# A change to a kernel

A Trainium2 kernel in Tile for eight cores. Each change is traced through the code before it is run; then its result is given, and at the end why.

## The inputs

From the reference program:

~~~python
D_MODEL = 2048
BATCH = 1
SEQ = 256
DEPTH = 2
EPS = 1e-6
MLA_HEADS = 8
MLA_Q_RANK = 512
MLA_KV_RANK = 256
MLA_NOPE = 128
MLA_ROPE = 64
MLA_V = 128
MLA_OUT = MLA_HEADS * MLA_V
ROPE_BASE = 10000.0
Q_BLOCK = 128
SSD_HEADS = 8
SSD_HEAD_DIM = 64
SSD_GROUPS = 2
SSD_STATE = 128
SSD_CONV = 4
SSD_CHUNK = 128
SSD_INNER = SSD_HEADS * SSD_HEAD_DIM
SSD_CONV_DIM = SSD_INNER + 2 * SSD_GROUPS * SSD_STATE
GLA_HEADS = 4
GLA_HEAD_K = 64
GLA_HEAD_V = 128
GLA_GATE_RANK = 16
GLA_GATE_TAU = 16.0
GLA_CHUNK = 64
GLA_KD = GLA_HEADS * GLA_HEAD_K
GLA_VD = GLA_HEADS * GLA_HEAD_V
D_FF = 5632
FFN_CONV = 3
D_MIX = MLA_OUT + SSD_INNER + GLA_VD
IN_SIZES = (MLA_Q_RANK, MLA_KV_RANK, MLA_ROPE,
            SSD_INNER, SSD_CONV_DIM, SSD_HEADS,
            GLA_KD, GLA_KD, GLA_VD, GLA_GATE_RANK, GLA_VD)
D_IN = MLA_Q_RANK + MLA_KV_RANK + MLA_ROPE + SSD_INNER + SSD_CONV_DIM + SSD_HEADS + 2 * GLA_KD + 2 * GLA_VD + GLA_GATE_RANK
~~~

The reference program's inputs, by name, type and shape, before any split over the cores:

~~~text
x: bfloat16 [1, 256, 2048]
attn_norm: bfloat16 [2, 2048]
w_in: bfloat16 [2, 2048, 3928]
mla_q_norm: bfloat16 [2, 512]
mla_w_uq: bfloat16 [2, 512, 1536]
mla_kv_norm: bfloat16 [2, 256]
mla_w_ukv: bfloat16 [2, 256, 2048]
ssd_conv_w: bfloat16 [2, 4, 1024]
ssd_conv_b: bfloat16 [2, 1024]
ssd_dt_bias: bfloat16 [2, 8]
ssd_a_log: bfloat16 [2, 8]
ssd_d: bfloat16 [2, 8]
ssd_norm: bfloat16 [2, 512]
gla_w_gk: bfloat16 [2, 16, 256]
gla_b_gk: bfloat16 [2, 256]
gla_norm: bfloat16 [2, 128]
w_out: bfloat16 [2, 2048, 2048]
ffn_norm: bfloat16 [2, 2048]
ffn_w_gate: bfloat16 [2, 2048, 5632]
ffn_w_up: bfloat16 [2, 2048, 5632]
ffn_dw_w: bfloat16 [2, 3, 5632]
ffn_dw_b: bfloat16 [2, 5632]
ffn_w_down: bfloat16 [2, 5632, 2048]
final_norm: bfloat16 [2048]
~~~

## The kernel

This version passes the check below. Parts that the changes do not touch are left out, as marked.

~~~python
import numpy as np
import concourse.bass as bass
from concourse import mybir
BF = mybir.dt.bfloat16
F32 = mybir.dt.float32
H = mybir.dt.float16
ACTF = mybir.ActivationFunctionType
ALU = mybir.AluOpType
AXL = mybir.AxisListType
AX = ("core_a", "core_b", "hbm")
G8 = [list(range(8))]
NEG = -1.0e30
def input_shard_spec():
    return {
        "x": (None, None, AX),
        "attn_norm": (None, AX),
        "ffn_norm": (None, AX),
        "final_norm": (AX,),
        "mla_w_uq": (None, None, AX),
        "mla_w_ukv": (None, None, AX),
        "w_out": (None, None, AX),
        "ffn_w_gate": (None, None, AX),
# ... lines 23 to 27 left out
def _consts():
# ... lines 29 to 45 left out
    MN = np.concatenate([mn, np.zeros((128, 128), np.float32), mn], axis=1)
# ... lines 47 to 61 left out
def kernel(tc, ins, outs):
# ... lines 63 to 68 left out
    V, S, P, T, SP = nc.vector, nc.scalar, nc.gpsimd, nc.tensor, nc.sync
    pid = nc.partition_id()
    from contextlib import ExitStack
    with ExitStack() as es:
# ... lines 73 to 77 left out
        BIG = {"grow": "bigA", "YC": "bigA", "DS0": "bigA", "ob0": "bigA", "DS1": "bigB", "ob1": "bigB", "garg": "bigB"}
        es.enter_context(tc.manual_schedule())
        def wk(shape, dt, name, bufs=1):
            return kp.tile(shape, dt, name=name, tag=BIG.get(name, name), bufs=bufs)
        NB = {"b": 5, "p": 1, "s": 2}
        def ps(name, dt=F32, tag="b"):
            w = 512 if dt == F32 else 1024
            return psp.tile([128, w], dt, name=name, tag=tag, bufs=NB[tag])
        def mm(out, lhsT, rhs, start, stop):
            return T.matmul(out, lhsT=lhsT, rhs=rhs, start=start, stop=stop, skip_group_check=True)
        act = S.activation
        def warm(n):
            pz = ps("pz", tag="s")
            for i in range(n):
                mm(pz[:, 0:256], identb, onesb, True, True)
        xl = wk([128, 2, 256], BF, "xl")
        SP.dma_start(xl[:], ins["x"][0].rearrange("(t p) c -> p t c", p=128))
        CA = cpool.tile([128, can.shape[1]], BF, name="CA")
        S.dma_start(CA[:], ca_d[:, :])
        identb = CA[:, 0:128]
        onesb = CA[:, 128:384]
        ga0 = cpool.tile([128, 2], BF, name="ga0")
        S.dma_start(ga0[:], ins["attn_norm"][0, :].rearrange("(j p) -> p j", p=128), allow_slow_non_contiguous=True)
        PR = wk([13, 704], BF, "PR")
        PRa = cpool.tile([12, 128], BF, name="PRa")
        PRMa = cpool.tile([128, 12], F32, name="PRMa")
        PRMn = cpool.tile([128, 4], F32, name="PRMn")
        zero2 = cpool.tile([128, 256], F32, name="zero2")
        dmy = cpool.tile([128, 1], F32, name="dmy")
        wgk = cpool.tile([128, 2, 128], BF, name="wgk")
        grow = wk([1, 2, 832], BF, "grow")
        uqt = cpool.tile([128, 5, 256], BF, name="uqt")
        kvt = cpool.tile([128, 4, 256], BF, name="kvt")
        identh_t = cpool.tile([128, 128], H, name="identh")
        identh = identh_t[:]
        onesh_t = cpool.tile([128, 128], H, name="onesh")
        onesh = onesh_t[:]
        cols = cpool.tile([128, 4], F32, name="cols")
        c16, qsc, chalf = cols[:, 0:1], cols[:, 1:2], cols[:, 2:3]
        half4 = cpool.tile([128, 4], F32, name="half4")
        PRM = cpool.tile([128, 6, 13], F32, name="PRM")
        CB = cpool.tile([128, cbn.shape[1]], BF, name="CB")
        FI = CB[:, 0:128]
# ... lines 121 to 123 left out
        MN = CB[:, 512:896]
        RP = cpool.tile([128, 256], F32, name="RP")
        rope = RP[:]
        U = cpool.tile([128, 384], H, name="U")
        U2 = cpool.tile([128, 256], H, name="U2")
        mmask = cpool.tile([128, 2], BF, name="mmask")
        spr = cpool.tile([1, 3, 2], BF, name="spr")
        sp3 = cpool.tile([128, 3, 2], F32, name="sp3")
        ngr = cpool.tile([1, 2, 128], BF, name="ngr")
        NG = cpool.tile([128, 2, 128], H, name="NG")
        gcol = cpool.tile([128, 2], F32, name="gcol")
        dgk = cpool.tile([128, 2, 4, 128], BF, name="dgk")
        wd5 = cpool.tile([128, 2048], BF, name="wd5")
        fa5 = cpool.tile([128, 256], H, name="fa5")
        dsk = cpool.tile([128, 2, 64], BF, name="dsk")
        Acol = cpool.tile([128, 2], F32, name="Acol")
# ... lines 140 to 154 left out
        def params_load0():
            P.dma_start(grow[0:1, :, 0:512], ins["mla_q_norm"][:, :].unsqueeze(0))
            P.dma_start(grow[0:1, :, 512:768], ins["mla_kv_norm"][:, :].unsqueeze(0))
# ... lines 158 to 174 left out
        def params_load2():
            d = P.dma_start
            for i, nm in enumerate(["ssd_dt_bias", "ssd_a_log", "ssd_d"]):
                d(spr[0:1, i, :], ins[nm][:, bass.ds(pid, 1)].rearrange("l o -> (l o)").unsqueeze(0), allow_slow_non_contiguous=True)
            d(ngr[0:1, :, 0:64], ins["gla_norm"][:, bass.ds((pid % 2) * 64, 64)].unsqueeze(0))
            d(ngr[0:1, :, 64:128], ins["ssd_norm"][:, bass.ds(pid * 64, 64)].unsqueeze(0))
        def params_a():
            V.tensor_copy(identh, identb)
            pgc = ps("pgc", tag="s")
            tpid = T.partition_id()
            for l in range(2):
                mm(pgc[0:104, l:l + 1], grow[0:1, l, bass.ds(tpid * 104, 104)], onesb[0:1, 0:1], True, True)
            V.tensor_copy(gcol[0:104, :], pgc[0:104, 0:2])
        def params_b():
            psr = ps("psr", tag="s")
            mm(psr[:, 0:6], onesb[0:1, 0:128], spr[0:1, :, :].rearrange("o a b -> o (a b)"), True, True)
            V.tensor_copy(sp3[:].rearrange("p a b -> p (a b)"), psr[:, 0:6])
            ppa = ps("ppa", BF, tag="s")
            T.transpose(ppa[:, 0:12], PRa[0:12, :], identb[0:12, 0:12])
            V.tensor_copy(PRMa[:], ppa[:, 0:12])
            V.tensor_scalar(PRMn[:, 0:2], PRMa[:, 10:12], 0.5, None, op0=ALU.mult)
            V.tensor_scalar(PRMn[:, 2:4], PRMa[:, 8:10], -1.0, None, op0=ALU.mult)
            for k in range(4):
                V.tensor_scalar(dgk[:, 0, k, :], identb, PRMa[:, k:k + 1], None, op0=ALU.mult)
        def params_c():
            ppr = ps("ppr", BF, tag="s")
            for m in range(6):
                n = 128 if m < 5 else 64
                T.transpose(ppr[0:n, 14 * m:14 * m + 13], PR[0:13, 128 * m:128 * m + n], identb[0:13, 0:13])
            pv6 = ppr[:, 0:84].rearrange("p (m c) -> p m c", c=14)
            V.tensor_copy(PRM[:, 0:5, :], pv6[:, 0:5, 0:13])
            V.tensor_copy(PRM[0:64, 5, :], pv6[0:64, 5, 0:13])
            for l in range(2):
                V.tensor_scalar(dsk[64:128, l, :], identb[64:128, 64:128], sp3[64:128, 2, l:l + 1], None, op0=ALU.mult)
        def params_d():
            for k in range(4):
                V.tensor_scalar(dgk[:, 1, k, :], identb, PRMa[:, 4 + k:5 + k], None, op0=ALU.mult)
        def params_n():
            png = ps("png", tag="s")
            mm(png[:, 0:256], onesb[0:1, 0:128], ngr[0:1, :, :].rearrange("o a b -> o (a b)"), True, True)
            V.tensor_copy(NG[:].rearrange("p a b -> p (a b)"), png[:, 0:256])
        def params_u():
            V.tensor_copy(U[:, 0:128], m01)
            V.memset(U[:, 128:384], 1.0)
            for h in range(2):
                V.tensor_copy(U2[:, 128 * h:128 * h + 128], m01)
        hold_on = [None]
        def hold(inst):
            hold_on[0] = inst
        def ld(out, in_, **kw):
            d = SP.dma_start(out, in_, **kw)
            if hold_on[0] is not None:
                tc.add_manual_dep(d.ins, hold_on[0].ins.name, mybir.DependencyInfo(mybir.DependencyClass.Sync, mybir.DependencyReason.DATA), reason="loads stand back for an exchange")
                hold_on[0] = None
        def emit(gen, n=None):
            k = 0
            while n is None or k < n:
                if next(gen, None) is None:
                    return
                k += 1
        def load_mla(l):
            uq, kv = uqt, kvt
            for h in range(2):
                SP.dma_start(uq[0:104, 2 * h:2 * h + 2, 0:192], ins["mla_w_uq"][l, 208 * h:208 * h + 208, :].rearrange("(s p) n -> p s n", p=104))
            SP.dma_start(uq[0:96, 4, 0:192], ins["mla_w_uq"][l, 416:512, :])
            SP.dma_start(kv[96:104, 0, :], ins["mla_w_ukv"][l, 0:8, :])
            SP.dma_start(kv[0:104, 1:3, :], ins["mla_w_ukv"][l, 8:216, :].rearrange("(s p) n -> p s n", p=104))
            SP.dma_start(kv[0:40, 3, :], ins["mla_w_ukv"][l, 216:256, :])
            return uq, kv
        def alloc_win():
            return (wpool.tile([128, 2, 8, 512], BF, name="w1", tag="w1", bufs=1),
                    wpool.tile([128, 2, 8, 129], BF, name="w2", tag="w2", bufs=1))
        def load_win(l, w1, w2, names, j):
            wi = ins["w_in"]
            segs = {
                "3": [(w1, 384, pid * 104, 104), (w1, 488, 3400, 16)],
                "v": [(w2, 0, pid * 64 + 2888, 64), (w2, 64, (pid + 1 - (pid % 2) * 2) * 64 + 2888, 64), (w2, 128, pid + 2368, 1)],
                "2": [(w1, 256, pid * 64 + 1856, 64), (w1, 320, pid * 64 + 1344, 64)],
                "0": [(w1, 0, (pid // 2) * 64 + 2376, 64), (w1, 64, (pid // 2) * 64 + 2632, 64)],
                "1": [(w1, 128, pid * 64 + 3416, 64), (w1, 192, pid * 64 + 832, 64)],
            }
            for nm in names:
                for (wt, o, c0, n) in segs[nm]:
                    cols = slice(c0, c0 + n) if isinstance(c0, int) else bass.ds(c0, n)
                    ld(wt[:, j, :, o:o + n], wi[l, :, cols].rearrange("(r j p) n -> j p r n", j=2, p=128)[j], allow_slow_non_contiguous=n == 1)
        def load_wout(l):
            wo = wpool.tile([128, 16, 256], BF, name="wo", tag="wo", bufs=1)
            src = ins["w_out"]
            for h in range(2):
                SP.dma_start(wo[0:64, 4 * h:4 * h + 4, :], src[l, 1536 + 256 * h:1792 + 256 * h, :].rearrange("(r p) n -> p r n", p=64))
                SP.dma_start(wo[64:128, 4 * h:4 * h + 4, :], src[l, 1024 + 256 * h:1280 + 256 * h, :].rearrange("(r p) n -> p r n", p=64))
            for h in range(4):
                SP.dma_start(wo[:, 8 + 2 * h:10 + 2 * h, :], src[l, 256 * h:256 * h + 256, :].rearrange("(r p) n -> p r n", p=128))
            return wo
        def mla_rot():
            V.tensor_scalar(uqt[0:104, :, 192:224], uqt[0:104, :, 160:192], -1.0, None, op0=ALU.mult)
            V.tensor_copy(uqt[0:104, :, 224:256], uqt[0:104, :, 128:160])
        def alloc_gu():
            return [wpool.tile([128, 4, 1408], BF, name="gu%d" % q, tag="gu%d" % q, bufs=1) for q in range(4)]
        def load_gu(l, gu, q):
            for r in range(4 * (q % 2), 4 * (q % 2) + 4):
                j = q // 2
                k0 = 256 * r + 128 * j
                gt = gu[q]
                for h in range(2):
                    ld(gt[:, r % 4, 352 * h:352 * h + 352], ins["ffn_w_gate"][l, k0:k0 + 128, 352 * h:352 * h + 352])
                    yield 1
                for h in range(2):
                    ld(gt[:, r % 4, 768 + 320 * h:1088 + 320 * h], ins["ffn_w_up"][l, k0:k0 + 128, 320 * h:320 * h + 320])
                    yield 1
                if r % 4 == 3:
                    h = r // 4
                    ld(gt[:, :, 704:768], ins["ffn_w_up"][l, 1024 * h:1024 * h + 1024, 640:704].rearrange("(r j p) n -> j p r n", j=2, p=128)[j])
                    yield 1
        def load_down(l):
            wd = [wpool.tile([128, 2048], BF, name="wd%d" % m, tag="wd%d" % m, bufs=1) for m in range(5)] + [wd5]
            for m in [5, 0, 1, 2, 3, 4]:
                n = 128 if m < 5 else 64
                for h in range(4):
                    ld(wd[m][0:n, 512 * h:512 * h + 512], ins["ffn_w_down"][l, 128 * m:128 * m + n, 512 * h:512 * h + 512])
            return wd
        X0 = [rpool.tile([128, 8, 256], H, name="X0%d" % j) for j in range(2)]
        X1 = [rpool.tile([128, 8, 256], H, name="X1%d" % j) for j in range(2)]
        SS0 = rpool.tile([128, 8, 4], F32, name="SS0")
        SS1 = rpool.tile([128, 8, 4], F32, name="SS1")
        MR = rpool.tile([128, 8, 256], H, name="MR")
        SSM = rpool.tile([128, 8, 4], F32, name="SSM")
        BC = rpool.tile([128, 8, 256], H, name="BC")
        YB = rpool.tile([128, 8, 256], H, name="YB")
        YA = rpool.tile([128, 8, 256], H, name="YA")
        SSY = rpool.tile([128, 8, 2], F32, name="SSY")
        DR = [YA, YB]
        recv = X0 + X1 + [SS0, SS1, MR, SSM, BC, YB, YA, SSY]
        NS = 40
        cc = es.enter_context(tc.collective(replica_groups=G8, shared_outs=[t[:] for t in recv], sems=NS))
        sems = list(cc.sems)
        def ag(out, in_, pat="R p f -> S p R f", how="repeat"):
            sem = sems.pop(0)
            inc = cc.remote_dma_broadcast_einops(out, in_, remote_sem=sem, **{how: pat})
            cc.wait_inc(sem, 16, acquire=[out])
        def sums(sq):
            pss = ps("pss", tag="s")
            for t in range(2):
                mm(pss[:, t:t + 1], sq[:, 128 * t:128 * t + 128], onesb[:, 0:1], True, True)
            return pss
        def send_x(Xb, j, xcol, gcl, defer=False):
            xp = wk([128, 256], H, "xp%d" % j)
            xi = V.tensor_scalar(xp[:], xcol, gcl, None, op0=ALU.mult)
            if defer and j == 1:
                hold(xi)
            ag(Xb[j][:], xp[:])
            sq = wk([128, 256], BF, "sq%d" % j)
            act(sq[:], xcol, ACTF.Square)
            return sq if defer else sums(sq)
        def last_t(j, xp):
            pt = ps("pt", H, tag="p")
            for t in range(2):
                T.transpose(pt[:, 128 * t:128 * t + 128], xp[:, 128 * t:128 * t + 128], identh)
            return pt
        def send_ss(SSb, pss_list):
            ssl = wk([128, 4], F32, "ssl")
            for j in range(2):
                V.tensor_copy(ssl[:, 2 * j:2 * j + 2], pss_list[j][:, 0:2])
            ag(SSb[:], ssl[:])
        def rstd(dst, src, scale, name):
            n = src.shape[-1]
            ve = wk([128, 4], F32, "ve" + name)
            V.tensor_scalar(ve[:, 0:n], src, scale, 1e-6, op0=ALU.mult, op1=ALU.add)
            P.tensor_tensor(dst, ve[:, 0:n], half4[:, 0:n], op=ALU.pow)
        def bcast_tok(rs, cols=(0, 1), tag="s"):
            dg = wk([128, 2, 128], H, "dg")
            for t in range(2):
                V.tensor_scalar(dg[:, t, :], identh, rs[:, cols[t]:cols[t] + 1], None, op0=ALU.mult)
            pb = ps("pb", tag=tag)
            mm(pb[:, 0:256], onesh, dg[:].rearrange("p a b -> p (a b)"), True, True)
            return pb
        def bcast_sb(rs, name, cols=(0, 1), dt=F32):
            pb = bcast_tok(rs, cols)
            rb = wk([128, 256], dt, name)
            act(rb[:], pb[:, 0:256], ACTF.Copy)
            return rb
        def rs_from(SSb, nm):
            ss = wk([128, 2], F32, "ss" + nm)
            V.tensor_reduce(ss[:], SSb[:].rearrange("p r (j t) -> p t r j", j=2), axis=AXL.XY, op=ALU.add)
            rs = wk([128, 2], F32, "rs" + nm)
            rstd(rs[:], ss[:], 1.0 / 2048, nm)
            return rs
# ... lines 362 to 384 left out
        wo = load_wout(0)
        gu = alloc_gu()
        emit(load_gu(0, gu, 0))
        emit(load_gu(0, gu, 1))
        g2, g3 = load_gu(0, gu, 2), load_gu(0, gu, 3)
        emit(g2, 8)
        u2 = wk([128, 260], H, "u2")
# ... lines 392 to 399 left out
        adt = wk([128, 4], F32, "adt")
        V.memset(adt[:], 0.0)
        params_a()
        def alloc_P():
            return [ps("P%d" % i) for i in range(4)] + [ps("P1x", tag="p")]
        def proj_j(nm, j):
            P3, PV, P0, P2, P1 = PT
            if nm == "v":
                for t in range(2):
                    for r in range(8):
                        mm(PV[:, 129 * t:129 * t + 129], X0[j][:, r, 128 * t:128 * t + 128], w2[:, j, r, :], j == 0 and r == 0 and t == 0, j == 1 and r == 7)
                return
            Pt, c0, n = {"3": (P3, 384, 120), "0": (P0, 0, 128), "2": (P2, 256, 128), "1": (P1, 128, 128)}[nm]
            for r in range(8):
                mm(Pt[0:n, 0:256], w1[:, j, r, c0:c0 + n], X0[j][:, r, :], j == 0 and r == 0, j == 1 and r == 7)
        PT = alloc_P()
        warm(14)
        for l in range(2):
            P3, PV, P0, P2, P1 = PT
            def proj(nm, l):
                for j in range(2) if l == 0 else (1,):
                    proj_j(nm, j)
# ... lines 422 to 438 left out
            for t in range(2):
                mm(pm[:, 2 * t:2 * t + 2], sq3[0:104, 128 * t:128 * t + 128], mmask[0:104, :], True, True)
            proj("v", l)
            ssm = wk([128, 2, 2], F32, "ssm")
            V.tensor_tensor(ssm[:], pm[:, 0:4].rearrange("p (t c) -> p t c", t=2), rs2[:].unsqueeze(2).to_broadcast([128, 2, 2]), op=ALU.mult)
            ag(SSM[:], ssm[:].rearrange("p t c -> p (t c)"))
            if l == 0:
                params_b()
            pg = ps("pg")
            mm(pg[:, 0:256], wgk[0:120, l, :], t3[0:120, :], True, True)
            gax = wk([128, 256], F32, "gax")
            act(gax[:], pg[:, 0:256], ACTF.Softplus, bias=PRMn[:, 2 + l:3 + l], scale=-1.0)
            dt = wk([128, 2], F32, "dt")
            for t in range(2):
                act(dt[:, t:t + 1], PV[:, 129 * t + 128:129 * t + 129], ACTF.Softplus, bias=sp3[:, 0, l:l + 1], scale=rs[:, t:t + 1])
            act(dmy[:], half4[:, 0:1], ACTF.Exp)
            if l == 0:
                act(Acol[:], sp3[:, 1, :], ACTF.Exp)
            vt = wk([128, 2, 128], H, "vt")
            for t in range(2):
                act(vt[:, t, :], PV[:, 129 * t:129 * t + 128], ACTF.Copy, scale=rs[:, t:t + 1])
            proj("2", l)
            gsc = wk([128, 256], F32, "gsc")
            V.tensor_tensor_scan(gsc[:], gax[:], zero2[:], 0.0, op0=ALU.add, op1=ALU.add)
            sg = wk([128, 256], F32, "sg")
            V.tensor_scalar(sg[:], gsc[:], c16, None, op0=ALU.mult)
            V.tensor_tensor(u2[:, 3:259], P2[:, 0:256], rb[:], op=ALU.mult)
            V.tensor_scalar(adt[:, 0:2], dt[:], Acol[:, l:l + 1], -1.0, op0=ALU.mult, op1=ALU.mult)
            V.tensor_copy(adt[:, 3:4], adt[:, 0:1])
            hl = wk([128, 2, 4], H, "hl")
            V.tensor_copy(hl[:, 0, :], adt[:])
            V.tensor_tensor(hl[:, 1, :], adt[:], hl[:, 0, :], op=ALU.subtract)
            qk = wk([128, 256], H, "qk")
            if l == 1:
                proj("0", l)
                V.scalar_tensor_tensor(qk[:], P0[:, 0:256], qsc, rb[:], op0=ALU.mult, op1=ALU.mult)
            garg = wk([128, 4, 256], F32, "garg")
            def garg_b(i):
                n, w = [(2, 128), (4, 64), (8, 32)][i]
                sgv = sg[:].rearrange("p (c w) -> p c w", w=w)
                V.tensor_tensor(garg[:, 1 + i, :].rearrange("p (c w) -> p c w", w=w), sgv, sgv[:, :, w // 2 - 1:w // 2].to_broadcast([128, n, w]), op=ALU.subtract)
            V.tensor_scalar(garg[:, 0, :], sg[:], sg[:, 127:128], 0.0, op0=ALU.subtract, op1=ALU.min)
            if l == 0:
                mla_rot()
                params_u()
                params_c()
            garg_b(0)
            pc = ps("pc")
            for k in range(4):
                mm(pc[:, 0:256], dgk[:, l, k, :], u2[:, k:k + 256], k == 0, k == 3)
            hth = wk([128, 256], F32, "hth")
            hti = act(hth[:], pc[:, 0:256], ACTF.Tanh, bias=PRMn[:, l:l + 1], scale=0.5)
            hx = wk([128, 256], F32, "hx")
            V.tensor_scalar(hx[:], pc[:, 0:256], 0.5, PRMn[:, l:l + 1], op0=ALU.mult, op1=ALU.add)
            bcx = wk([128, 256], H, "bcx")
            bci = V.scalar_tensor_tensor(bcx[:], hth[:], 1.0, hx[:], op0=ALU.add, op1=ALU.mult)
            if l == 1:
                hold(bci)
                emit(g0)
                wo = load_wout(1)
                g1 = load_gu(1, gu, 1)
                emit(g1, 9)
            ag(BC[0:64], bcx[0:64, :])
            sm4 = wk([128, 4], F32, "sm4")
            V.tensor_reduce(sm4[:], SSM[:].rearrange("p r c -> p c r"), axis=AXL.X, op=ALU.add)
            smv = sm4[:].rearrange("p (t c) -> p c t", t=2)
            V.tensor_scalar(smv[:, 0, :], smv[:, 0, :], 0.5, None, op0=ALU.mult)
            rm = wk([128, 4], F32, "rm")
            rstd(rm[:], sm4[:], 1.0 / 256, "m")
            pk2 = ps("pk2")
            mm(pk2[:, 0:256], selrot[0:104, :], MR[0:104, 7, :], True, True)
            pq2 = ps("pq2")
            for s in range(5):
# ... lines 512 to 516 left out
            V.tensor_tensor(tk[:], pk2[:, 0:256], rope, op=ALU.mult)
            tq = wk([128, 256], H, "tq")
            V.tensor_tensor(tq[:], pq2[:, 0:256], rope, op=ALU.mult)
            garg_b(1)
            garg_b(2)
            V.tensor_scalar(garg[:, 1:3, :], garg[:, 1:3, :], 0.0, None, op0=ALU.min)
            dgm = wk([128, 2, 128], H, "dg")
            for t in range(2):
                V.tensor_scalar(dgm[:, t, :], identh, rm[:, 2 * t + 1:2 * t + 2], None, op0=ALU.mult)
            V.tensor_scalar(garg[:, 3, :], garg[:, 3, :], 40.0, None, op0=ALU.min)
            pq = ps("pq")
            for s in range(5):
                mm(pq[:, 0:256], uq[0:104, s, 0:128], MR[0:104, s, :], s == 0, s == 4)
            prk = ps("prk", tag="s")
            mm(prk[:, 0:256], onesh, dgm[:].rearrange("p a b -> p (a b)"), True, True)
            rkb = wk([128, 256], F32, "rkb")
            act(rkb[:], prk[:, 0:256], ACTF.Copy)
            qn = wk([128, 256], H, "qn")
            act(qn[:], pq[:, 0:256], ACTF.Copy)
            pf = ps("pf")
            mm(pf[:, 0:256], FI, tk[:], True, True)
# ... lines 538 to 572 left out
            gk = wk([128, 4, 256], BF, "gk")
            def gate_qk():
                V.tensor_tensor(gk[0:64], ge[64:128], qk[64:128, :].unsqueeze(1).to_broadcast([64, 4, 256]), op=ALU.mult)
                V.tensor_tensor(gq[0:64], ge[0:64], qk[0:64, :].unsqueeze(1).to_broadcast([64, 4, 256]), op=ALU.mult)
            if l == 1:
                gate_qk()
            for t in range(2):
                n = 128 * (t + 1)
                psq = ps("psq")
                mm(psq[:, 0:n], qn[:, 128 * t:128 * t + 128], kn[:, 0:n], True, False)
                mm(psq[:, 0:n], tq[:, 128 * t:128 * t + 128], kd[:, 0:n], False, False)
                mm(psq[:, n - 128:n], identb, mlaneg, False, True)
                psqs.append(psq)
            def mla_max():
                ppl, dql = [], []
                for t in range(2):
                    n = 128 * (t + 1)
                    psq = psqs[t]
                    V.tensor_reduce(mx[:, t:t + 1], psq[:, 0:n], axis=AXL.X, op=ALU.max)
                    V.tensor_scalar(nb[:, t:t + 1], mx[:, t:t + 1], rqc[:, 2 * t:2 * t + 1], -1.0, op0=ALU.mult, op1=ALU.mult)
                    pp = wk([128, 256], H, "pp%d" % t)
                    act(pp[:, 0:n], psq[:, 0:n], ACTF.Exp, bias=nb[:, t:t + 1], scale=rqc[:, 2 * t:2 * t + 1], accum_out=sme[:, t:t + 1])
                    ppl.append(pp)
                return ppl, dql
            if l == 0:
                ppl, dql = mla_max()
                proj("0", l)
                V.scalar_tensor_tensor(qk[:], P0[:, 0:256], qsc, rb[:], op0=ALU.mult, op1=ALU.mult)
                params_n()
            pv = ps("pv")
            for t in range(2):
                for s in range(4):
                    mm(pv[:, 128 * t:128 * t + 128], MR[0:104, 4 + s, 128 * t:128 * t + 128], kv[0:104, s, 128:256], s == 0 and t == 0, s == 3)
            vm = wk([128, 2, 128], H, "vm")
            for t in range(2):
                act(vm[:, t, :], pv[:, 128 * t:128 * t + 128], ACTF.Copy, scale=rm[:, 2 * t + 1:2 * t + 2])
            psc = ps("psc", tag="s")
            goff = T.partition_id() // 4 * 2
            for i in range(2):
                mm(psc[:, 0:256], BC[0:64, bass.ds(goff + i, 1), 0:128].rearrange("p a f -> p (a f)"),
                   BC[0:64, bass.ds(goff + 4 + i, 1), :].rearrange("p a f -> p (a f)"), i == 0, False)
            for i in range(2):
                mm(psc[:, 256:384], BC[0:64, bass.ds(goff + i, 1), 128:256].rearrange("p a f -> p (a f)"),
                   BC[0:64, bass.ds(goff + 4 + i, 1), 128:256].rearrange("p a f -> p (a f)"), False, i == 1)
            proj("1", l)
            if l == 0:
                gate_qk()
            else:
                ppl, dql = mla_max()
            sT = wk([128, 384], BF, "sT")
            V.tensor_tensor(sT[:], psc[:, 0:384], dec[:], op=ALU.mult)
            rz = wk([128, 256], F32, "rz")
            V.scalar_tensor_tensor(rz[:], P1[:, 0:256], 0.5, rb[:], op0=ALU.mult, op1=ALU.mult)
            trz = wk([128, 256], F32, "trz")
            act(trz[:], rz[:], ACTF.Tanh)
            psd = ps("psd")
            mm(psd[:, 0:256], zw[0:64, :], gq[0:64, 0, :], True, False)
            mm(psd[:, 256:384], gk[0:64, 0, 0:128], gq[0:64, 0, 128:256], False, False)
            for c in range(2):
# ... lines 632 to 641 left out
            at = wk([128, 3, 128], H, "at")
            act(at[:, 1, :], psd[:, 256:384], ACTF.Copy)
            for c in range(2):
                V.tensor_tensor(at[:, 2 * c, :], psd[:, 128 * c:128 * c + 128], m01, op=ALU.mult)
            srz = wk([128, 256], F32, "srz")
            V.scalar_tensor_tensor(srz[:], trz[:], 1.0, rz[:], op0=ALU.add, op1=ALU.mult)
            py = ps("py")
            mm(py[64:128, 0:256], xdt[:, 0, :], sT[:, 0:256], True, False)
            mm(py[64:128, 0:256], dsk[64:128, l, :], bcx[64:128, :], False, False)
            mm(py[64:128, 128:256], xdt[:, 1, :], sT[:, 256:384], False, True)
            y2 = wk([128, 256], F32, "y2")
            V.tensor_tensor(y2[64:128, :], py[64:128, 0:256], srz[64:128, :], op=ALU.mult)
            ysq = wk([128, 256], BF, "ysq")
            act(ysq[64:128, :], y2[64:128, :], ACTF.Square)
            po = ps("po")
            mm(po[:, 0:256], vt[:, 0, :], at[:, 0:2, :].rearrange("p a b -> p (a b)"), True, False)
            mm(po[:, 128:256], vt[:, 1, :], at[:, 2, :], False, True)
            gsq = wk([128, 256], BF, "gsq")
            act(gsq[:], po[:, 0:256], ACTF.Square)
# ... lines 661 to 667 left out
            V.tensor_copy(ssy[:], pys[:, 0:2])
            ag(SSY[:], ssy[:])
            gr2 = wk([128, 2], F32, "gr2")
            rstd(gr2[:], pn[:, 0:2], 1.0 / 128, "g")
            warm(6)
            for t in range(2):
                V.reciprocal(rcp[:, t:t + 1], sme[:, t:t + 1])
                dq = wk([128, 128], H, "dq%d" % t)
                V.tensor_scalar(dq[:], identh, rcp[:, t:t + 1], None, op0=ALU.mult)
                dql.append(dq)
            ptp = ps("ptp")
            for t in range(2):
# ... lines 680 to 682 left out
            pT = wk([128, 3, 128], H, "pT")
            act(pT[:].rearrange("p a b -> p (a b)"), ptp[:, 0:384], ACTF.Copy)
            po2 = ps("po2")
            mm(po2[:, 0:256], vm[:, 0, :], pT[:, 0:2, :].rearrange("p a b -> p (a b)"), True, False)
            mm(po2[:, 128:256], vm[:, 1, :], pT[:, 2, :], False, True)
            Y1 = wk([128, 256], H, "Y1")
            act(Y1[:], po2[:, 0:256], ACTF.Copy)
            warm(6)
            V.tensor_tensor(y2[0:64, :], po[0:64, 0:256], srz[0:64, :], op=ALU.mult)
            sy = wk([128, 2], F32, "sy")
            V.tensor_reduce(sy[:], SSY[:].rearrange("p r t -> p t r"), axis=AXL.X, op=ALU.add)
            ry = wk([128, 2], F32, "ry")
            rstd(ry[:], sy[:], 1.0 / 512, "y")
# ... lines 696 to 698 left out
            for (lo, hi, rr, nm) in [(0, 64, gr2, "dg"), (64, 128, ry, "dgy")]:
# ... lines 700 to 702 left out
                mm(pnb[lo:hi, 0:256], NG[:, l, lo:hi], dgn[:].rearrange("p a b -> p (a b)"), True, True)
            hold(V.tensor_tensor(Y2[:], y2[:], pnb[:, 0:256], op=ALU.mult))
            if l == 0:
                emit(g2)
                emit(g3, 6)
            else:
                emit(g1)
                g2, g3 = load_gu(1, gu, 2), load_gu(1, gu, 3)
            ag(YB[:], Y2[:])
            pw = [ps("pw%d" % j) for j in range(2)]
            for j in range(2):
                for r in range(8):
                    mm(pw[j][:, 0:256], wo[:, 8 + r, 128 * j:128 * j + 128], YA[:, r, :], r == 0, False)
            x1 = [None, None]
            sqs = []
# ... lines 718 to 728 left out
            if l == 0:
                w1n, w2n = alloc_win()
                load_win(1, w1n, w2n, "320v1", 0)
                load_mla(1)
            PG = [ps("pgu%d" % m, tag="b" if m < 5 else "p") for m in range(6)]
            def ffn_mm(m, j):
                if m < 5:
                    for gi in range(2):
                        for r in range(8):
                            st = j == 0 and r == 0 and gi == 0
                            mm(PG[m][:, 256 * gi:256 * gi + 256], gu[j * 2 + r // 4][:, r % 4, 768 * gi + 128 * m:768 * gi + 128 * m + 128], X1[j][:, r, :], st, j == 1 and r == 7)
                else:
                    for r in range(8):
                        mm(PG[m][:, 0:256], gu[j * 2 + r // 4][:, r % 4, 640:768], X1[j][:, r, :], j == 0 and r == 0, j == 1 and r == 7)
# ... lines 743 to 748 left out
            def ffn_tail(pend):
                m, n, ut, fs = pend
                a = wk([128, 256], H, "fa%d" % m) if m < 5 else fa5
                V.tensor_tensor(a[0:n, :], ut[0:n, :], fs[0:n, :], op=ALU.mult)
                acts[m] = a
# ... lines 754 to 773 left out
            DS = [wk([128, 8, 256], H, "DS%d" % j) for j in range(2)]
            x2 = [None, None]
            pss = []
            def gnext(j):
                return PRM[:, j, 9:10] if l == 0 else PRM[:, j, 12:13]
            MO = [5, 0, 1, 2, 3, 4]
            def down_mm(pd, j, i, ms):
                for h in range(2):
                    c = 2 * (2 * i + h) + j
                    for m in ms:
                        mm(pd[:, 256 * h:256 * h + 256], wd[m][:, 128 * c:128 * c + 128], acts[m][:], m == 5 and h == 0, m == 4)
            sq2, xps = [None, None], [None, None]
            def reduce_x2(j):
                pu = ps("pu", tag="s")
                for r in range(8):
                    mm(pu[:, 0:256], identh, DR[j][:, r, :], r == 0, r == 7)
                x2[j] = wk([128, 256], F32, "xa%d" % j)
                V.tensor_tensor(x2[j][:], pu[:, 0:256], x1[j][:], op=ALU.add)
                sq = wk([128, 256], BF, "sq%d" % j)
                act(sq[:], x2[j][:], ACTF.Square)
                xp = wk([128, 256], H, "xp%d" % j)
                xi = V.tensor_scalar(xp[:], x2[j][:], gnext(j), None, op0=ALU.mult)
                if l == 0 and j == 1:
                    hold(xi)
                sq2[j], xps[j] = sq, xp
            def finish_x2(j):
                if l == 0:
                    ag(X0[j][:], xps[j][:])
                else:
                    pt = last_t(j, xps[j])
                    xt = wk([128, 256], H, "xt%d" % j)
                    if j == 0:
                        act(xt[:], pt[:, 0:256], ACTF.Copy)
                    else:
                        V.tensor_copy(xt[:], pt[:, 0:256])
                    ag(X0[j][:], xt[:])
            for j in range(2):
# ... lines 811 to 832 left out
                        finish_x2(0)
                if l == 0 and j == 0:
                    hold(di)
                    load_win(1, w1n, w2n, "320", 1)
                ag(DR[j][:], DS[j][:], pat="R p S f -> S p R f", how="rearrange")
            if l == 0:
                pss0 = sums(sq2[0])
                params_d()
                mla_rot()
                act(dmy[:], half4[:, 0:1], ACTF.Softplus)
                w1, w2 = w1n, w2n
                PT = alloc_P()
# ... lines 845 to 847 left out
            else:
                reduce_x2(0)
                finish_x2(0)
                pss0 = sums(sq2[0])
                warm(6)
            reduce_x2(1)
            if l == 0:
                gu = alloc_gu()
                load_win(1, w1n, w2n, "v1", 1)
                g0 = load_gu(1, gu, 0)
                emit(g0, 6)
            send_ss(SS0, [pss0, sums(sq2[1])])
            finish_x2(1)
            if l == 0:
# ... lines 862 to 877 left out
~~~

## The check

Each version is built for the chip and then run in the instruction-level simulator with its race detector on. The run must end, and the outputs must be finite and agree with the reference within bounds. A version can fail by a data race, a semaphore race, a deadlock, NaN or inf, wrong values, a read of memory that it has not written, or a refusal by the build. The simulator fills memory that was never written with NaN and refuses most reads of bytes that still belong to an earlier tile. Tile gives a tile its slot at its first write; tiles of one tag take their slots in the order in which the code first writes them, while other ready work may be reordered; a deadlock over slots is found when the kernel is built.

## Change 1, to the kernel above

~~~diff
--- before.py
+++ after.py
@@ -448,63 +448,64 @@
             mm(pg[:, 0:256], wgk[0:120, l, :], t3[0:120, :], True, True)
             gax = wk([128, 256], F32, "gax")
             act(gax[:], pg[:, 0:256], ACTF.Softplus, bias=PRMn[:, 2 + l:3 + l], scale=-1.0)
+            act(gax[:], gax[:], ACTF.Copy, scale=c16)
             dt = wk([128, 2], F32, "dt")
             for t in range(2):
                 act(dt[:, t:t + 1], PV[:, 129 * t + 128:129 * t + 129], ACTF.Softplus, bias=sp3[:, 0, l:l + 1], scale=rs[:, t:t + 1])
             act(dmy[:], half4[:, 0:1], ACTF.Exp)
             if l == 0:
                 act(Acol[:], sp3[:, 1, :], ACTF.Exp)
-            vt = wk([128, 2, 128], H, "vt")
-            for t in range(2):
-                act(vt[:, t, :], PV[:, 129 * t:129 * t + 128], ACTF.Copy, scale=rs[:, t:t + 1])
+                act(Acol[:], Acol[:], ACTF.Copy, scale=-1.0)
+            act(adt[:, 0:2], dt[:], ACTF.Copy, scale=Acol[:, l:l + 1])
+            act(adt[:, 3:4], dt[:, 0:1], ACTF.Copy, scale=Acol[:, l:l + 1])
+            hl = wk([128, 2, 4], H, "hl")
+            act(hl[:, 0, :], adt[:], ACTF.Copy)
             proj("2", l)
-            gsc = wk([128, 256], F32, "gsc")
-            V.tensor_tensor_scan(gsc[:], gax[:], zero2[:], 0.0, op0=ALU.add, op1=ALU.add)
+            u2i = V.tensor_tensor(u2[:, 3:259], P2[:, 0:256], rb[:], op=ALU.mult)
             sg = wk([128, 256], F32, "sg")
-            V.tensor_scalar(sg[:], gsc[:], c16, None, op0=ALU.mult)
-            V.tensor_tensor(u2[:, 3:259], P2[:, 0:256], rb[:], op=ALU.mult)
-            V.tensor_scalar(adt[:, 0:2], dt[:], Acol[:, l:l + 1], -1.0, op0=ALU.mult, op1=ALU.mult)
-            V.tensor_copy(adt[:, 3:4], adt[:, 0:1])
-            hl = wk([128, 2, 4], H, "hl")
-            V.tensor_copy(hl[:, 0, :], adt[:])
-            V.tensor_tensor(hl[:, 1, :], adt[:], hl[:, 0, :], op=ALU.subtract)
+            V.tensor_tensor_scan(sg[:], gax[:], zero2[:], 0.0, op0=ALU.add, op1=ALU.add)
             qk = wk([128, 256], H, "qk")
             if l == 1:
                 proj("0", l)
-                V.scalar_tensor_tensor(qk[:], P0[:, 0:256], qsc, rb[:], op0=ALU.mult, op1=ALU.mult)
             garg = wk([128, 4, 256], F32, "garg")
             def garg_b(i):
                 n, w = [(2, 128), (4, 64), (8, 32)][i]
                 sgv = sg[:].rearrange("p (c w) -> p c w", w=w)
                 V.tensor_tensor(garg[:, 1 + i, :].rearrange("p (c w) -> p c w", w=w), sgv, sgv[:, :, w // 2 - 1:w // 2].to_broadcast([128, n, w]), op=ALU.subtract)
             V.tensor_scalar(garg[:, 0, :], sg[:], sg[:, 127:128], 0.0, op0=ALU.subtract, op1=ALU.min)
-            if l == 0:
-                mla_rot()
-                params_u()
-                params_c()
-            garg_b(0)
+            V.tensor_tensor(hl[:, 1, :], adt[:], hl[:, 0, :], op=ALU.subtract)
             pc = ps("pc")
             for k in range(4):
                 mm(pc[:, 0:256], dgk[:, l, k, :], u2[:, k:k + 256], k == 0, k == 3)
             hth = wk([128, 256], F32, "hth")
-            hti = act(hth[:], pc[:, 0:256], ACTF.Tanh, bias=PRMn[:, l:l + 1], scale=0.5)
+            act(hth[:], pc[:, 0:256], ACTF.Tanh, bias=PRMn[:, l:l + 1], scale=0.5)
             hx = wk([128, 256], F32, "hx")
-            V.tensor_scalar(hx[:], pc[:, 0:256], 0.5, PRMn[:, l:l + 1], op0=ALU.mult, op1=ALU.add)
-            bcx = wk([128, 256], H, "bcx")
-            bci = V.scalar_tensor_tensor(bcx[:], hth[:], 1.0, hx[:], op0=ALU.add, op1=ALU.mult)
-            if l == 1:
-                hold(bci)
-                emit(g0)
-                wo = load_wout(1)
-                g1 = load_gu(1, gu, 1)
-                emit(g1, 9)
-            ag(BC[0:64], bcx[0:64, :])
+            act(hx[:], pc[:, 0:256], ACTF.Identity, bias=PRMn[:, l:l + 1], scale=0.5)
+            vt = wk([128, 2, 128], H, "vt")
+            for t in range(2):
+                act(vt[:, t, :], PV[:, 129 * t:129 * t + 128], ACTF.Copy, scale=rs[:, t:t + 1])
             sm4 = wk([128, 4], F32, "sm4")
             V.tensor_reduce(sm4[:], SSM[:].rearrange("p r c -> p c r"), axis=AXL.X, op=ALU.add)
             smv = sm4[:].rearrange("p (t c) -> p c t", t=2)
             V.tensor_scalar(smv[:, 0, :], smv[:, 0, :], 0.5, None, op0=ALU.mult)
             rm = wk([128, 4], F32, "rm")
             rstd(rm[:], sm4[:], 1.0 / 256, "m")
+            if l == 0:
+                mla_rot()
+                params_u()
+            else:
+                V.scalar_tensor_tensor(qk[:], P0[:, 0:256], qsc, rb[:], op0=ALU.mult, op1=ALU.mult)
+            garg_b(0)
+            garg_b(1)
+            bcx = wk([128, 256], H, "bcx")
+            bci = V.scalar_tensor_tensor(bcx[:], hth[:], 1.0, hx[:], op0=ALU.add, op1=ALU.mult)
+            if l == 1:
+                hold(bci)
+                wo = load_wout(1)
+                g1, g2 = load_gu(1, gu, 1), load_gu(1, gu, 2)
+                emit(g1)
+                emit(g2, 4)
+            ag(BC[0:64], bcx[0:64, :])
             pk2 = ps("pk2")
             mm(pk2[:, 0:256], selrot[0:104, :], MR[0:104, 7, :], True, True)
             pq2 = ps("pq2")
@@ -517,7 +518,6 @@
             V.tensor_tensor(tk[:], pk2[:, 0:256], rope, op=ALU.mult)
             tq = wk([128, 256], H, "tq")
             V.tensor_tensor(tq[:], pq2[:, 0:256], rope, op=ALU.mult)
-            garg_b(1)
             garg_b(2)
             V.tensor_scalar(garg[:, 1:3, :], garg[:, 1:3, :], 0.0, None, op0=ALU.min)
             dgm = wk([128, 2, 128], H, "dg")
@@ -527,6 +527,8 @@
             pq = ps("pq")
             for s in range(5):
                 mm(pq[:, 0:256], uq[0:104, s, 0:128], MR[0:104, s, :], s == 0, s == 4)
+            if l == 0:
+                proj("0", l)
             prk = ps("prk", tag="s")
             mm(prk[:, 0:256], onesh, dgm[:].rearrange("p a b -> p (a b)"), True, True)
             rkb = wk([128, 256], F32, "rkb")
@@ -574,8 +576,9 @@
             def gate_qk():
                 V.tensor_tensor(gk[0:64], ge[64:128], qk[64:128, :].unsqueeze(1).to_broadcast([64, 4, 256]), op=ALU.mult)
                 V.tensor_tensor(gq[0:64], ge[0:64], qk[0:64, :].unsqueeze(1).to_broadcast([64, 4, 256]), op=ALU.mult)
-            if l == 1:
-                gate_qk()
+            if l == 0:
+                V.scalar_tensor_tensor(qk[:], P0[:, 0:256], qsc, rb[:], op0=ALU.mult, op1=ALU.mult)
+            gate_qk()
             for t in range(2):
                 n = 128 * (t + 1)
                 psq = ps("psq")
@@ -595,17 +598,11 @@
                     ppl.append(pp)
                 return ppl, dql
             if l == 0:
-                ppl, dql = mla_max()
-                proj("0", l)
-                V.scalar_tensor_tensor(qk[:], P0[:, 0:256], qsc, rb[:], op0=ALU.mult, op1=ALU.mult)
-                params_n()
+                proj("1", l)
             pv = ps("pv")
             for t in range(2):
                 for s in range(4):
                     mm(pv[:, 128 * t:128 * t + 128], MR[0:104, 4 + s, 128 * t:128 * t + 128], kv[0:104, s, 128:256], s == 0 and t == 0, s == 3)
-            vm = wk([128, 2, 128], H, "vm")
-            for t in range(2):
-                act(vm[:, t, :], pv[:, 128 * t:128 * t + 128], ACTF.Copy, scale=rm[:, 2 * t + 1:2 * t + 2])
             psc = ps("psc", tag="s")
             goff = T.partition_id() // 4 * 2
             for i in range(2):
@@ -614,17 +611,15 @@
             for i in range(2):
                 mm(psc[:, 256:384], BC[0:64, bass.ds(goff + i, 1), 128:256].rearrange("p a f -> p (a f)"),
                    BC[0:64, bass.ds(goff + 4 + i, 1), 128:256].rearrange("p a f -> p (a f)"), False, i == 1)
-            proj("1", l)
-            if l == 0:
-                gate_qk()
-            else:
-                ppl, dql = mla_max()
+            if l == 1:
+                proj("1", l)
             sT = wk([128, 384], BF, "sT")
             V.tensor_tensor(sT[:], psc[:, 0:384], dec[:], op=ALU.mult)
             rz = wk([128, 256], F32, "rz")
             V.scalar_tensor_tensor(rz[:], P1[:, 0:256], 0.5, rb[:], op0=ALU.mult, op1=ALU.mult)
             trz = wk([128, 256], F32, "trz")
             act(trz[:], rz[:], ACTF.Tanh)
+            ppl, dql = mla_max()
             psd = ps("psd")
             mm(psd[:, 0:256], zw[0:64, :], gq[0:64, 0, :], True, False)
             mm(psd[:, 256:384], gk[0:64, 0, 0:128], gq[0:64, 0, 128:256], False, False)
@@ -643,6 +638,9 @@
             act(at[:, 1, :], psd[:, 256:384], ACTF.Copy)
             for c in range(2):
                 V.tensor_tensor(at[:, 2 * c, :], psd[:, 128 * c:128 * c + 128], m01, op=ALU.mult)
+            vm = wk([128, 2, 128], H, "vm")
+            for t in range(2):
+                act(vm[:, t, :], pv[:, 128 * t:128 * t + 128], ACTF.Copy, scale=rm[:, 2 * t + 1:2 * t + 2])
             srz = wk([128, 256], F32, "srz")
             V.scalar_tensor_tensor(srz[:], trz[:], 1.0, rz[:], op0=ALU.add, op1=ALU.mult)
             py = ps("py")
@@ -653,6 +651,7 @@
             V.tensor_tensor(y2[64:128, :], py[64:128, 0:256], srz[64:128, :], op=ALU.mult)
             ysq = wk([128, 256], BF, "ysq")
             act(ysq[64:128, :], y2[64:128, :], ACTF.Square)
+            warm(2)
             po = ps("po")
             mm(po[:, 0:256], vt[:, 0, :], at[:, 0:2, :].rearrange("p a b -> p (a b)"), True, False)
             mm(po[:, 128:256], vt[:, 1, :], at[:, 2, :], False, True)
@@ -669,7 +668,10 @@
             ag(SSY[:], ssy[:])
             gr2 = wk([128, 2], F32, "gr2")
             rstd(gr2[:], pn[:, 0:2], 1.0 / 128, "g")
-            warm(6)
+            if l == 0:
+                params_c()
+                params_n()
+            warm(4)
             for t in range(2):
                 V.reciprocal(rcp[:, t:t + 1], sme[:, t:t + 1])
                 dq = wk([128, 128], H, "dq%d" % t)
@@ -687,7 +689,6 @@
             mm(po2[:, 128:256], vm[:, 1, :], pT[:, 2, :], False, True)
             Y1 = wk([128, 256], H, "Y1")
             act(Y1[:], po2[:, 0:256], ACTF.Copy)
-            warm(6)
             V.tensor_tensor(y2[0:64, :], po[0:64, 0:256], srz[0:64, :], op=ALU.mult)
             sy = wk([128, 2], F32, "sy")
             V.tensor_reduce(sy[:], SSY[:].rearrange("p r t -> p t r"), axis=AXL.X, op=ALU.add)
@@ -706,9 +707,10 @@
                 emit(g2)
                 emit(g3, 6)
             else:
-                emit(g1)
-                g2, g3 = load_gu(1, gu, 2), load_gu(1, gu, 3)
+                g3 = load_gu(1, gu, 3)
+                emit(g2, 7)
             ag(YB[:], Y2[:])
+            warm(5 if l == 0 else 9)
             pw = [ps("pw%d" % j) for j in range(2)]
             for j in range(2):
                 for r in range(8):
@@ -730,6 +732,7 @@
                 w1n, w2n = alloc_win()
                 load_win(1, w1n, w2n, "320v1", 0)
                 load_mla(1)
+                load_win(1, w1n, w2n, "3v201", 1)
             PG = [ps("pgu%d" % m, tag="b" if m < 5 else "p") for m in range(6)]
             def ffn_mm(m, j):
                 if m < 5:
@@ -833,7 +836,9 @@
                         finish_x2(0)
                 if l == 0 and j == 0:
                     hold(di)
-                    load_win(1, w1n, w2n, "320", 1)
+                    gu = alloc_gu()
+                    g0 = load_gu(1, gu, 0)
+                    emit(g0, 7)
                 ag(DR[j][:], DS[j][:], pat="R p S f -> S p R f", how="rearrange")
             if l == 0:
                 pss0 = sums(sq2[0])
@@ -852,10 +857,7 @@
                 warm(6)
             reduce_x2(1)
             if l == 0:
-                gu = alloc_gu()
-                load_win(1, w1n, w2n, "v1", 1)
-                g0 = load_gu(1, gu, 0)
-                emit(g0, 6)
+                emit(g0)
             send_ss(SS0, [pss0, sums(sq2[1])])
             finish_x2(1)
             if l == 0:
~~~

### Trace

1. The hunks, in order.
- Gate block: a second ACT pass scales `gax` by `c16`. `Acol` is negated at l=0. `adt` and `hl[:,0,:]` move to ACT. `gsc` goes and the scan writes `sg` directly. `vt` moves below `hx`, and `hx` becomes an ACT `Identity`. `params_c()` leaves its place. `qk` (l=1), `mla_rot`, `params_u`, `garg_b(0)`, `garg_b(1)`, `bcx` and the BC send move below `rstd(rm…)`. The l=1 loads are re-split: `emit(g0)` goes, all of `g1`, 4 of `g2`.
- `garg_b(1)` leaves its later place.
- `proj("0", l)` at l=0 moves after `pq`, tag "b".
- l=0 `qk` and both `gate_qk()` calls come before the `psq` matmuls.
- `mla_max()` and `params_n()` leave the l=0 block, and `proj("1")` enters it, tag "p". `vm` leaves.
- `proj("1")` for l=1 stays behind `psc`; `mla_max()` moves after `trz`.
- `vm` moves after `at`. `warm(2)` goes before `po`.
- `params_c()` and `params_n()` come after the SSY send, then `warm(4)`. The second `warm(6)` goes.
- `emit(g2, 7)`, `warm(5 or 9)` before `pw`.
- `load_win(…,"3v201",1)` moves ahead of the FFN. `alloc_gu` and 7 pieces of `g0` move to j=0 of the down stage, and `emit(g0)` follows `reduce_x2(1)`.

2. Is the gate arithmetic unchanged? Before, `sg = scan(gax) * c16`, with `op0=ALU.add`, `op1=ALU.add`, a `zero2` operand and a start of 0.0. Now `sg = scan(gax * c16)`. `c16` is one value per partition, so it factors out of the sum along the free axis. Any difference in rounding is only in fp32. A `Copy` with a [128,1] scale already serves `vt`. The in-place ACT read and write uses the same addresses, and Tile orders it after the Softplus. The values agree.

3. Is the sign of `adt` kept? Before: `dt * Acol * -1.0`. Now `act(Acol[:], Acol[:], ACTF.Copy, scale=-1.0)` stands at 16 spaces, inside `if l == 0:`, so it runs once. At l=1 `Acol[:, 1:2]` is still negative, since both columns were negated. `adt[:, 0:2]` and `adt[:, 3:4]` are then both negative multiples, with column 2 left at 0.0 by `V.memset(adt[:], 0.0)`. `hl[:, 0, :]` reads all four written columns, and `hl[:, 1, :]` follows on the Vector engine. No printed line outside reads `Acol`.

4. Does `hx` change? `pc*0.5 + PRMn[:, l:l+1]` equals `Identity(scale*in + bias)`, and the Trainium skill on ScalarE gives exactly that affine form. `PRMn` is written in `params_b`, which runs before at l=0.

5. Can the PSUM slots of tag "b" (5) close a cycle? At l=1 the four of `PT` plus `pg` make five; P3 is read before `pg`, as `t3` feeds it. `pc` then takes a freed bank. PV is now held until `vt`, whose ACT work follows `hx`, and `hx` waits only on `pc`, already on the PE queue before `pk2`. P0 is held until `qk`, which waits only for `rb` and for Vector work behind SSM. `pk2` and `pq2` can reuse P3, `pg` and P2. At l=0 P0 is held from `pq` across the left-out lines 538 to 572, whose bank count is not visible; the demand there cannot be formed. Later `psq`, `psq`, `pv` are three, and `mla_max` comes before `psd` in code, so two of them free. No cycle shows in the printed lines.

6. Tag "p": is P1 in anyone's way at l=0? It is written by `proj("1")` and read by `rz`; no printed "p" tile is first written between. `pgu5` comes afterwards. That closes.

7. The moved parameter routines: who reads what they write, and where? `params_n` writes `NG`. Its printed reader is `mm(pnb[lo:hi, 0:256], NG[:, l, lo:hi], …)`, which lies after the SSY send, so `NG` is ready. `params_u` writes `U` and `U2`; it now runs before the BC send, and its readers are not before that in print.

8. `params_c` writes two things: `PRM` and `dsk`. `PRM` is read by `gnext` in the FFN stage, later; line 718 onward is also later. `dsk` is written by
`V.tensor_scalar(dsk[64:128, l, :], identb[64:128, 64:128], sp3[64:128, 2, l:l + 1], …)`
for both l. Its reader is
`mm(py[64:128, 0:256], dsk[64:128, l, :], bcx[64:128, :], False, False)`.
Where does that stand against the new call? In the loop body the order is: `srz`, `py = ps("py")`, the `dsk` matmul, `y2[64:128]`, `ysq`, `warm(2)`, `po`, `gsq`, the left-out lines 661 to 667, `ag(SSY…)`, `gr2`, and only then `if l == 0: params_c()`. At l=0 the matmul is therefore traced before any printed write of `dsk`.

9. Could anything else write `dsk` first? `dsk = cpool.tile([128, 2, 64], BF, name="dsk")` is only an allocation. `params_a`, `params_b`, `params_d`, `params_n` and `params_u` are printed in full and do not name it. Before the change, `params_c()` stood in the l=0 block before `garg_b(0)`, ahead of `py`; that call is the one removed. Some set-up lines (memsets and loads) are left out, and a fill of `dsk` there cannot be excluded, but the passing version needed none: its rows 64:128 are fully written before use. With such a fill the D skip term of the SSD branch would be lost at l=0 and the values would be wrong.

10. Could the scheduler put the write first? The dependencies come from the traced order: the read precedes the write, so the later write may only wait for the read. There is no edge from `params_c` to the matmul at l=0. At l=1 `dsk[:, 1, :]` is already written. The failure is on the first layer, on every core and every schedule.

11. Remaining places. `w1n` and `w2n` are one-buffer tags, now filled for j=1 before the FFN; all reads of the l=0 `w1` and `w2` (last by `proj("1")`) are earlier, so the slot frees. `gu` is reallocated after the FFN matmuls that read it. `load_gu` yields 17 times per quarter (4 rows of 4, plus 1): `g2` at l=1 has 4+7=11 sent, and its rest depends on the left-out lines 718 to 728. At l=1 `hold(bci)` is taken by the first `ld` of `g1`, as `load_wout` uses `SP.dma_start`. `ppr` and `png` take "s" banks after `pys` and `pn` are read by `ssy` and `gr2`.

12. Weighing. The certain fault is the `dsk` read in `py` at l=0, before its only printed writer. The matmul reads bytes of a tile that has never been written, which the check would refuse, or which would spread NaN were the read let through. A hidden memset would turn it into wrong values. The unseen bank demand across lines 538 to 572 is only a possibility. The forecast is a read of unwritten memory.

Verdict before the run: it reads memory that it has not written, or goes out of bounds (chance of passing: 3 in 100).

### Result

The version read memory that it had not written, or went out of bounds.

~~~text
concourse.bass_interp.WorkerFailure: Worker process crashed during simulation: 1 (exit code 1), 7 (exit code 1)
Worker 1 raised RuntimeError: Attempt to read data for sbuf tensor dsk_152 (id: 37) accessed memory that's uninitialized
(The other workers' errors are in this exception's `raised`, and on stderr.)
~~~

## Trying a fix

Step 8 found it: worker 1's `dsk_152` is the `dsk` tile that the `py` matmul reads at l=0, ahead of the moved `params_c()`. The repair must write `dsk` earlier; `params_u` runs after `params_b` fills `sp3`, so the PSUM work in `params_c` can stay late.

~~~diff
--- before.py
+++ after.py
@@ -205,6 +205,4 @@
             V.tensor_copy(PRM[:, 0:5, :], pv6[:, 0:5, 0:13])
             V.tensor_copy(PRM[0:64, 5, :], pv6[0:64, 5, 0:13])
-            for l in range(2):
-                V.tensor_scalar(dsk[64:128, l, :], identb[64:128, 64:128], sp3[64:128, 2, l:l + 1], None, op0=ALU.mult)
         def params_d():
             for k in range(4):
@@ -215,4 +213,6 @@
             V.tensor_copy(NG[:].rearrange("p a b -> p (a b)"), png[:, 0:256])
         def params_u():
+            for l in range(2):
+                V.tensor_scalar(dsk[64:128, l, :], identb[64:128, 64:128], sp3[64:128, 2, l:l + 1], None, op0=ALU.mult)
             V.tensor_copy(U[:, 0:128], m01)
             V.memset(U[:, 128:384], 1.0)
~~~

Both layers' `dsk` blocks are written before `py`, from `sp3` and `identb`, which are ready by then. The two Vector writes need no PSUM slot or new space, and the build had already accepted the slot order. `PRM` and `NG` have only later printed readers. What remains is a fault hidden behind the early stop: a left-out reader of a moved tile, or a race around the re-split loads and exchanges. Chance of passing: 83 in 100.

The patched version passed the check.

The run confirms that the patched version builds and passes, not on a chip. It cures the fault: the two `dsk` writes now stand in `params_u`, while `params_c` and `params_n` stay behind the SSY send. It gives up only the late place of those two Vector writes, which at l=0 now come ahead of `bcx` and the BC send. The printed code shows no other place to mend. The change's other hunks were never tested alone.

## Why change 1 failed

Tile takes its dependencies from the traced order, so a write traced after a read can only wait for that read and never feed it. In the kernel before the change, the call of `params_c` stood behind `params_b`, which fills `sp3`, and well ahead of `py`; that place protected the read.

A chip would be harmed. No printed line fills those rows before the matmul, and the message shows that not all of them were filled, so the SSD skip term at l=0 would be formed in part or in whole from whatever SBUF held (not run).

The trace in hindsight. The forecast was right. Step 8 decided it, by listing both tiles that `params_c` writes and placing the `py` matmul ahead of the new call. Step 10 added why no schedule could turn the order round. The count of 17 pieces per quarter in step 11 (4 rows of 4, plus 1) recounts correctly. Step 5, on banks across lines 538 to 572, and step 11, on `pys` and `pn`, rested on left-out lines. Step 9 left open a hidden fill of `dsk`; the message settles that not all the bytes read had one. The bank doubt of step 5 is answered for the check by the patched version, which keeps `proj("0", l)` after `pq` and still builds and passes. The trace named no second fault, and the run showed none.

To carry over. When a set-up routine that writes several tiles is moved later, list each tile it writes and compare the first read of every one with the new call's place, not only the tile the move was meant for.
